# A change to a kernel

A Trainium2 kernel in raw Bass for eight cores. Each change is traced through the code before it is run; then its result is given, and at the end why.

## The inputs

From the reference program:

~~~python
D_MODEL = 1024
BATCH = 8
SEQ = 2048
DEPTH = 4
GRID_W = 64
CTX_LEN = 256
HEAD_DIM = 64
MIX_HALF = D_MODEL // 2
N_Q_HEADS = MIX_HALF // HEAD_DIM
KV_GROUP = 4
N_KV_HEADS = N_Q_HEADS // KV_GROUP
WINDOW = 128
ATTN_BLOCK = 128
AX_DIM = HEAD_DIM // 2
ROPE_BASE = 10000.0
POOL_WIDTH = MIX_HALF
POOL_WINDOWS = (2, 4, 8, 16)
N_POOL_GROUPS = len(POOL_WINDOWS)
POOL_GROUP = POOL_WIDTH // N_POOL_GROUPS
CONV_WIDTH = 31
MLP_HIDDEN = 4 * D_MODEL
Q_WIDTH = N_Q_HEADS * HEAD_DIM
KV_WIDTH = N_KV_HEADS * HEAD_DIM
IN_WIDTH = POOL_WIDTH + Q_WIDTH + 2 * KV_WIDTH
N_EVEN = (DEPTH + 1) // 2
N_ODD = DEPTH // 2
NORM_EPS = 1e-6
NEG_LOGIT = -1e30
kernel_name = 'hybrid_pool_swa_conformer_dit'
def setup_inputs(seed: int = 0) -> dict:
    key = jax.random.key(seed)
    ks = jax.random.split(key, 24)
    f32 = jnp.float32
    D = D_MODEL
    def nrm(k, shape, s):
        return jax.random.normal(k, shape, f32) * s
    return {
        'x': nrm(ks[0], (BATCH, SEQ, D), 1.0),
        'c': nrm(ks[1], (BATCH, D), 1.0),
        'ctx': nrm(ks[2], (BATCH, CTX_LEN, D), 1.0),
        'c_ctx': nrm(ks[3], (D,), 1.0),
        'w_mod': nrm(ks[4], (DEPTH, D, 6 * D), 0.5 * D ** -0.5),
        'b_mod': nrm(ks[5], (DEPTH, 6 * D), 0.02),
        'norm1_g': 1.0 + nrm(ks[6], (DEPTH, D), 0.02),
        'norm2_g': 1.0 + nrm(ks[7], (DEPTH, D), 0.02),
        'mix_w_in': nrm(ks[8], (N_EVEN, D, IN_WIDTH), D ** -0.5),
        'pool_w': nrm(ks[9], (N_EVEN, N_POOL_GROUPS, POOL_GROUP, POOL_GROUP), POOL_GROUP ** -0.5),
        'pool_scale': 1.0 + nrm(ks[10], (N_EVEN, POOL_WIDTH), 0.02),
        'attn_sink': nrm(ks[11], (N_EVEN, N_Q_HEADS), 0.5),
        'mix_w_out': nrm(ks[12], (N_EVEN, POOL_WIDTH + Q_WIDTH, D), (POOL_WIDTH + Q_WIDTH) ** -0.5),
        'conv_w_pw1': nrm(ks[13], (N_ODD, D, 2 * D), D ** -0.5),
        'conv_w_dw': nrm(ks[14], (N_ODD, CONV_WIDTH, D), CONV_WIDTH ** -0.5),
        'conv_b_dw': nrm(ks[15], (N_ODD, D), 0.02),
        'conv_ln_g': 1.0 + nrm(ks[16], (N_ODD, D), 0.02),
        'conv_ln_b': nrm(ks[17], (N_ODD, D), 0.02),
        'conv_w_pw2': nrm(ks[18], (N_ODD, D, D), D ** -0.5),
        'mlp_w1': nrm(ks[19], (DEPTH, D, MLP_HIDDEN), D ** -0.5),
        'mlp_w2': nrm(ks[20], (DEPTH, MLP_HIDDEN, D), MLP_HIDDEN ** -0.5),
        'final_g': 1.0 + nrm(ks[21], (D,), 0.02),
    }
~~~

## The kernel

This version passes the check below. Parts that the changes do not touch are left out, as marked.

~~~python
import numpy as np
from contextlib import ExitStack
import concourse.bass as bass
import concourse.mybir as mybir
from concourse.bass_utils import run_bass_kernel_spmd
F32 = mybir.dt.float32
BF16 = mybir.dt.bfloat16
ALU = mybir.AluOpType
AF = mybir.ActivationFunctionType
D = 1024
S = 2048
L = 256
NT = S + L
DEPTH = 4
EVB = -300
# ... lines 16 to 19 left out
CONVW = 31
HALF = 15
GL = 32
GC = GL + S + 64
GW = GC + L + 32
# ... lines 25 to 32 left out
class Sched:
# ... lines 34 to 38 left out
            self.E[n] = Eng(n, stack.enter_context(nc.semaphore("s_" + n)))
# ... lines 40 to 47 left out
    def _deps(self, eng, reads, writes):
        deps = {}
        def add(e, c):
# ... lines 51 to 80 left out
            eng.q.append(("wait", e.sem, c))
# ... lines 82 to 192 left out
        self.parts = parts
        self.size = size
        self.view = view
        self.slot = None
# ... lines 197 to 202 left out
    def k(self, i=0):
        return (self, i)
    def keys(self):
        return [(self, i) for i in range(self.parts)]
# ... lines 207 to 282 left out
class Rec:
# ... lines 284 to 291 left out
    def add(self, eng, emit, reads, writes, cost, dma=None, table=None, bias=0, soft=(), hold=(), pieces=1):
# ... lines 293 to 298 left out
        o.cost = cost
        o.dma = dma
        o.pieces = pieces
# ... lines 302 to 321 left out
        for s_ in soft:
# ... lines 323 to 388 left out
    def schedule(self):
# ... lines 390 to 474 left out
        while done < len(ops) or ev:
# ... lines 476 to 531 left out
            for o in batch:
                if o is None:
                    continue
                if type(o) is list:
                    for vb in o[0].bufs:
                        vb.left -= 1
                        if vb.left == 0:
                            for j in range(vb.size):
                                vb.pool.free[vb.slot + j] = True
# ... lines 541 to 546 left out
                if type(o) is tuple and len(o) == 3:
                    dqs[0 if o[0].eng == "sp" else 1].append(o)
# ... lines 549 to 558 left out
                for s_ in o.succ:
                    s_.npred -= 1
                    lat = LATPE if (o.eng != "pe" and s_.eng == "pe") else 0.0
                    s_.ready = max(s_.ready, now + lat)
                    if s_.npred == 0:
                        seq += 1
                        if s_.ready <= now + 1e-9:
                            for vb in s_.bufs:
                                vb.hot = True
                            heap_push(ready[s_.eng], (s_.prio, s_.i))
# ... lines 569 to 576 stand in the diff
    return GL + t0 if t0 < S else GC + t0 - S
def build(info=None):
    due = None
    best = None
    for _ in range(PASSES):
        got = {}
        _build(got, due, True)
        if best is None or got["total"] < best[0]:
            best = (got["total"], due)
        due = got["due"]
    return _build(info, best[1], False)
def _build(info, due, dry):
    nc = bass.Bass("TRN2", target_bir_lowering=False, dynamic_dma_scratch_size=4096)
    dt_in = {}
    def din(name, shape):
        dt_in[name] = nc.dram_tensor(name, list(shape), F32, kind="ExternalInput").ap()
        return dt_in[name]
    xp = din("xp", [128, 8 * NT])
    vecd = din("vecp", [128, sum(n for _, n in VEC_LAYOUT)])
    w_mod = din("w_mod", [DEPTH * 12, 128, 4096])
    w_kv = din("w_kv", [2, 128, 2048])
    w_q = din("w_q", [2, 128, 4096])
    w_u = din("w_u", [2, 128, 4096])
# ... lines 600 to 614 stand in the diff
        X = [SB("X%d" % t, [128, 8, TN[t]], F32) for t in range(5)]
        H = [SB("H%d" % t, [128, 8, TN[t]], BF16) for t in range(5)]
        WR = [SB("wr%d" % i, [128, 4096], BF16) for i in range(NSLOT)]
        nvec = sum(n for _, n in VEC_LAYOUT)
        VEC = SB("VEC", [128, nvec], F32)
        MODV2 = [SB("MODV%d" % i, [128, 96], F32) for i in range(2)]
        AB2 = [SB("AB%d" % i, [128, 64], F32) for i in range(2)]
        SC = SB("SC", [128, 16], BF16)
# ... lines 623 to 633 stand in the diff
        CMEAN = CONSTB[:, 544:672]
        CSQ = CONSTB[:, 672:800]
        voff = {}
        o_ = 0
        for nm, n in VEC_LAYOUT:
            voff[nm] = o_
            o_ += n
        def vec(nm, a, b):
            return VEC[:, voff[nm] + a: voff[nm] + b]
# ... lines 643 to 649 left out
        class Layout:
            def __init__(self, top=False):
                self.lo = 0
                self.hi = ARENA_W - GLOBAL_W
                self.top = top
                self.mine = []
            def pool(self, name, count, words, reserve=1, strict=False):
                slots = []
                for _ in range(count):
                    if self.top:
                        self.hi -= words
                        slots.append((self.hi, self.hi + words))
                    else:
                        slots.append((self.lo, self.lo + words))
                        self.lo += words
                assert self.lo <= self.hi, ("arena", name, self.lo, self.hi)
                p = Pool(name, slots, min(reserve, count - 1), strict)
                for i, (a, b) in enumerate(slots):
                    for (q, j, c, d) in arena_live:
                        if c < b and a < d and q not in self.mine:
                            p.blockers[i].append((q, j))
                for i, (a, b) in enumerate(slots):
                    arena_live.append((p, i, a, b))
                self.mine.append(p)
                R.pools.append(p)
                return p
        GLOBAL_W = 0
        NF, NB = 6, 3
# ... lines 678 to 680 left out
        f_p = gl.pool("f", NF, 512, 1)
# ... lines 682 to 687 left out
        def buf(pool, name, view, parts=1):
            return VBuf(pool, name, parts, 1, view)
# ... lines 690 to 741 left out
        def c_dve(n, kind="tt"):
            if kind == "stt":
                return (n + 124) / 960.0
            if kind == "2x":
                return (n / 2 + 66) / 960.0
            return (n + 66) / 960.0
        def ACT(func, f, reads, writes, n, ptr=0, soft=(), bias=0):
            tab = {"Exp": "exp", "Ln": "exp", "Sigmoid": "sig", "Silu": "silu", "Tanh": "silu"}.get(func)
            fn = {"Exp": AF.Exp, "Ln": AF.Ln, "Silu": AF.Silu, "Tanh": AF.Tanh, "Copy": AF.Copy, "Sigmoid": AF.Sigmoid,
                  "Identity": AF.Identity, "Square": AF.Square, "Relu": AF.Relu}[func]
            def emit(Sd):
                out, in_, kw = f()
                Sd.op("act", "activation", (out, in_, fn), kw, phys(reads), phys(writes))
            return R.add("act", emit, reads, writes, c_act(n, ptr), table=tab, soft=soft, bias=bias)
        def DVE(meth, f, reads, writes, cost, eng="dve", bias=0, hold=()):
            def emit(Sd):
                Sd.op(eng, meth, f(), None, phys(reads), phys(writes))
            return R.add(eng, emit, reads, writes, cost, bias=bias, hold=hold)
        def PE(f, reads, writes, cost, bias=0, hold=(), dst=()):
            def emit(Sd):
                lst = f()
                n_ = len(lst)
                for i_, (out, lhsT, rhs, st_, sp_, rd, wr) in enumerate(lst):
                    Sd.mm(out, lhsT, rhs, st_, sp_, phys(rd), phys(wr), i_ == n_ - 1)
            return R.add("pe", emit, reads, writes, cost, bias=bias, hold=hold, soft=R.after(dst))
        def DMA(q, chan, f, reads, writes, nbytes, cost=None, soft=(), bias=0, pieces=1):
            def emit(Sd):
                ch = chan() if callable(chan) else chan
                Sd.dmas(q, Sd.chan(ch), f(), phys(reads), phys(writes))
            return R.add(q, emit, reads, writes, cost if cost is not None else (0.55 if q == "pool" else 0.4), dma=nbytes, soft=soft, bias=bias, pieces=pieces)
        MMC = 0.2157
        def slab(src, cols=4096):
            vb = VBuf(wpool, "w", 1, 1, "w")
            step = cols // WSPLIT
            DMA("pool", lambda: "w%d" % vb.slot, lambda: [(vb.ap[:, i * step:(i + 1) * step], src[:, i * step:(i + 1) * step]) for i in range(WSPLIT)],
                [], vb.keys(), 128 * cols * 4, cost=0.52 * WSPLIT, pieces=WSPLIT)
            return vb
        def hk(t):
            return [k for c in range(8) for k in hc_(t, c)]
        def hc_(t, c):
            return [("H", t, c)] if c < 4 else [("H", t, c, b) for b in range(TN[t] // 128)]
        def hq(t, nl):
            return [("H", t, c, nl) for c in range(4, 8)]
# ... lines 785 to 791 stand in the diff
        ACT("Silu", lambda: (SC[:, :], vec("cvec", 0, 16), {}), VK, [("sc",)], 16)
        def load_x(t, after=()):
            DMA("sp", "x%d" % t, lambda: [(X[t][:, :, :], xp[:, 8 * T0[t]:8 * (T0[t] + TN[t])].rearrange("p (c n) -> p c n", c=8))],
                list(after), [("X", t, c) for c in range(8)], 128 * 8 * TN[t] * 4)
        def mod_slab(l, j, bias=0):
            lb = l % 2
            w = slab(w_mod[l * 12 + j])
            pb = ps("pmod")
            def f():
                lst = []
                wv = w.ap.rearrange("p (k n) -> p k n", k=8)
                for jj in range(4):
                    for k in range(8):
                        lst.append((pb.ap[:, jj * 2:jj * 2 + 2], wv[:, k, jj * 128:(jj + 1) * 128], SC[:, k * 2:k * 2 + 2], k == 0, k == 7,
                                    w.keys() + [("sc",)], pb.keys()))
                return lst
            PE(f, w.keys() + [("sc",)], pb.keys(), 32 * 0.025)
            mv = MODV2[lb][:, :].rearrange("p (j s) -> p j s", s=2)
            bm = vec("bmod", l * 48, (l + 1) * 48)
            DVE("tensor_tensor", lambda: (mv[:, 4 * j:4 * j + 4, :], pb.ap[:, 0:8].rearrange("p (j s) -> p j s", s=2),
                                          bm[:, 4 * j:4 * j + 4].unsqueeze(2).broadcast_to([128, 4, 2]), ALU.add),
                pb.keys() + VK, [("modv", lb, j)], 0.2)
            nrm = {3: 0, 9: 1}.get(j)
            if nrm is not None:
                g = vec("n1g" if nrm == 0 else "n2g", l * 8, (l + 1) * 8)
# ... lines 817 to 821 left out
                sh = mv[:, (3 * nrm) * 8:(3 * nrm + 1) * 8, :]
                for s_ in range(2):
                    DVE("scalar_tensor_tensor", lambda s_=s_: (ab[:, nrm, 0, :, s_], scv[:, :, s_], 1.0, g, ALU.add, ALU.mult),
# ... lines 825 to 829 left out
        def gate(l, which, c, s_):
            q = ((3 * which + 2) * 8 + c) * 2 + s_
            return MODV2[l % 2][:, q:q + 1]
# ... lines 833 to 836 left out
        def rstd_chain(pa, n, comb, func_out):
            pass
        def norm(t, l, nrm):
            n = TN[t]
            s_ = 1 if t == 4 else 0
            for c2 in range(4):
                ACT("Square", lambda c2=c2: (H[t][:, 2 * c2:2 * c2 + 2, :], X[t][:, 2 * c2:2 * c2 + 2, :], {}),
                    [("X", t, 2 * c2), ("X", t, 2 * c2 + 1)], hc_(t, 2 * c2) + hc_(t, 2 * c2 + 1), 2 * n)
            pa = ps("pst", parts=4, zone=1)
            def f():
                return [(pa.ap[32 * (c % 4):32 * (c % 4) + 32, 0:n], ONES[:, :], H[t][:, c, :], c < 4, c >= 4,
                         hc_(t, c) + [("ones",)], [pa.k(c % 4)]) for c in range(8)]
            PE(f, hk(t) + [("ones",)], pa.keys(), 0.55 * n / 512)
            hi = buf(b_p, "hi", "bf")
            s2 = buf(b_p, "s2", "bf")
            ACT("Copy", lambda: (hi.ap[:, 0:n], pa.ap[:, 0:n], {}), pa.keys(), hi.keys(), n, bias=EVB)
            DVE("scalar_tensor_tensor", lambda: (s2.ap[:, 0:n], hi.ap[:, 0:n], vec("negm", 0, 1), pa.ap[:, 0:n], ALU.mult, ALU.add),
                hi.keys() + pa.keys() + VK, s2.keys(), c_dve(n, "stt"), bias=EVB)
            pb = ps("prs")
            PE(lambda: [(pb.ap[:, 0:n], COMB, s2.ap[:, 0:n], True, True, s2.keys() + CK, pb.keys())], s2.keys() + CK, pb.keys(), MMC * n / 512)
            rst = buf(f_p, "rst", "f")
            ACT("Ln", lambda: (rst.ap[:, 0:n], pb.ap[:, 0:n], {"bias": EPST[:, 0:1], "scale": 1.0}), pb.keys() + [("eps",)], rst.keys(), n, 1)
            ACT("Exp", lambda: (rst.ap[:, 0:n], rst.ap[:, 0:n], {"scale": -0.5}), rst.keys(), rst.keys(), n)
            for c in range(8):
                tm = buf(f_p, "tmp", "f")
                if l is None:
                    DVE("scalar_tensor_tensor", lambda c=c, tm=tm: (tm.ap[:, 0:n], X[t][:, c, :], vec("fing", c, c + 1), rst.ap[:, 0:n], ALU.mult, ALU.mult),
                        [("X", t, c)] + rst.keys() + VK, tm.keys(), c_dve(n, "stt"))
                    DMA("sp", lambda tm=tm: "o%d" % tm.slot, lambda c=c, tm=tm: [(outp[:, 8 * T0[t] + c * n:8 * T0[t] + (c + 1) * n], tm.ap[:, 0:n])],
                        tm.keys(), [("out", t, c)], 128 * n * 4)
                else:
                    DVE("scalar_tensor_tensor", lambda c=c, tm=tm: (tm.ap[:, 0:n], X[t][:, c, :], abv(l, nrm, 0, c, s_), rst.ap[:, 0:n], ALU.mult, ALU.mult),
# ... lines 869 to 875 stand in the diff
                pb = ps("po")
                sl = slabs_[oc // 4]
                def f(oc=oc, pb=pb, sl=sl):
                    wv = sl.ap.rearrange("p (k n) -> p k n", k=8)
# ... lines 880 to 886 stand in the diff
            hid_p = lay.pool("hid", 3, 1024)
            last_l = l == DEPTH - 1
            for e_ in range(8):
                wa = slab(w1[l * 8 + e_])
                wb = slab(w2[l * 8 + e_])
                hids = {}
                def stage1(t):
                    n = TN[t]
                    hb = buf(hid_p, "hid", "bf", parts=4)
                    hids[t] = hb
                    for hc in range(4):
                        pb = ps("ph")
                        def f(hc=hc, pb=pb, wa=wa):
                            wv = wa.ap.rearrange("p (k n) -> p k n", k=8)
                            return [(pb.ap[:, 0:n], wv[:, k, hc * 128:(hc + 1) * 128], H[t][:, k, :], k == 0, k == 7,
                                     wa.keys() + hc_(t, k), pb.keys()) for k in range(8)]
                        r = buf(f_p, "rb", "f")
                        PE(f, wa.keys() + hk(t), pb.keys(), 8 * MMC * n / 512, hold=[hb, r])
                        ACT("Relu", lambda pb=pb, r=r: (r.ap[:, 0:n], pb.ap[:, 0:n], {}), pb.keys(), r.keys(), n, bias=EVB)
                        DVE("tensor_tensor", lambda hc=hc, r=r: (hb.ap[:, hc * 512:hc * 512 + n], r.ap[:, 0:n], r.ap[:, 0:n], ALU.mult),
                            r.keys(), [hb.k(hc)], c_dve(n), bias=EVB)
                def stage2(t):
                    n = TN[t]
                    s_ = 1 if t == 4 else 0
                    hb = hids[t]
                    for oc in range(8):
                        pb = ps("pm")
                        def f(oc=oc, pb=pb, wb=wb):
                            wv = wb.ap.rearrange("p (k n) -> p k n", k=4)
                            return [(pb.ap[:, 0:n], wv[:, kk, oc * 128:(oc + 1) * 128], hb.ap[:, kk * 512:kk * 512 + n], kk == 0, kk == 3,
                                     wb.keys() + [hb.k(kk)], pb.keys()) for kk in range(4)]
                        PE(f, wb.keys() + hb.keys(), pb.keys(), 4 * MMC * n / 512)
                        DVE("scalar_tensor_tensor", lambda oc=oc, pb=pb: (X[t][:, oc, :], pb.ap[:, 0:n], gate(l, 1, oc, s_), X[t][:, oc, :], ALU.mult, ALU.add),
# ... lines 920 to 936 left out
        def even_mixer(l, upd, pre=None):
            i2 = l // 2
            lay = Layout()
# ... lines 940 to 980 left out
            def proj(t, full):
# ... lines 982 to 997 left out
                for b in range(nb):
                    pv = ps("pv")
# ... lines 1000 to 1005 left out
                    def fu(b=b, pu=pu, pv=pv):
                        wv = kv.ap[:, 0:2048].rearrange("p (k n) -> p k n", k=8)
                        wuv = wu.ap.rearrange("p (k n) -> p k n", k=8)
                        lst = []
# ... lines 1010 to 1015 left out
                    rd = hk(t) + kv.keys() + (wu.keys() if full else [])
# ... lines 1017 to 1089 left out
            def poolmix(t):
# ... lines 1091 to 1094 left out
                for g4 in range(4):
                    pdd = ps("pdd")
                    def f(g4=g4, pdd=pdd):
                        lst = []
# ... lines 1099 to 1133 left out
            if first:
# ... lines 1135 to 1137 left out
                load_x(3, [("X", 1, 0)])
# ... lines 1139 to 1141 left out
            wo = [slab(w_out[i2 * 2]), slab(w_out[i2 * 2 + 1])]
# ... lines 1143 to 1158 left out
            poolmix(3)
            if upd:
                out(4)
            out(0)
            att(2)
            out(1)
            att(3)
            out(2)
            out(3)
# ... lines 1168 to 1188 stand in the diff
                n = TN[t]
                for c in range(8):
                    cc = c % 2
                    sl = P1[c // 2]
                    pa = ps("pa")
                    pg = ps("pg")
                    sg = buf(f_p, "sig", "f")
                    g = buf(c_p, "gst", "bf")
                    for (colo, pb) in ((256 + cc * 128, pg), (cc * 128, pa)):
                        def f(colo=colo, pb=pb, sl=sl):
                            wv = sl.ap.rearrange("p (k n) -> p k n", k=8)
                            return [(pb.ap[:, 0:n], wv[:, k, colo:colo + 128], H[t][:, k, :], k == 0, k == 7,
# ... lines 1201 to 1209 stand in the diff
                gr = buf(grep_p, "grep", "bf")
                if t == 4:
# ... lines 1212 to 1252 stand in the diff
                DVE("scalar_tensor_tensor", lambda: (s2.ap[:, 0:n], hi.ap[:, 0:n], vec("negm", 0, 1), pst.ap[:, 0:n], ALU.mult, ALU.add),
                    hi.keys() + pst.keys() + VK, s2.keys(), c_dve(n, "stt"), bias=EVB)
                pm = ps("pmean")
                pq = ps("psq")
                PE(lambda: [(pm.ap[:, 0:n], CMEAN, s2.ap[:, 0:n], True, True, s2.keys() + CK, pm.keys()),
                            (pq.ap[:, 0:n], CSQ, s2.ap[:, 0:n], True, True, s2.keys() + CK, pq.keys())],
                   s2.keys() + CK, pm.keys() + pq.keys(), 2 * MMC * n / 512)
                m = buf(f_p, "mean", "f")
                v = buf(f_p, "var", "f")
                ACT("Copy", lambda: (m.ap[:, 0:n], pm.ap[:, 0:n], {}), pm.keys(), m.keys(), n, bias=EVB)
                DVE("tensor_tensor", lambda: (v.ap[:, 0:n], m.ap[:, 0:n], m.ap[:, 0:n], ALU.mult), m.keys(), v.keys(), c_dve(n), bias=EVB)
                DVE("scalar_tensor_tensor", lambda: (v.ap[:, 0:n], v.ap[:, 0:n], -1.0, pq.ap[:, 0:n], ALU.mult, ALU.add), v.keys() + pq.keys(), v.keys(), c_dve(n, "stt"), bias=EVB)
                DVE("tensor_scalar_max", lambda: (v.ap[:, 0:n], v.ap[:, 0:n], 0.0), v.keys(), v.keys(), c_dve(n, "2x"), bias=EVB)
                ACT("Ln", lambda: (v.ap[:, 0:n], v.ap[:, 0:n], {"bias": EPST[:, 0:1], "scale": 1.0}), v.keys() + [("eps",)], v.keys(), n, 1)
# ... lines 1267 to 1276 stand in the diff
                yfs = []
                for c in range(8):
# ... lines 1279 to 1285 stand in the diff
                glu(4)
            glu(0)
            for c in range(8):
                build_dg(c)
            if has4:
                dwln(4)
            glu(1)
            dwln(0)
# ... lines 1294 to 1296 left out
            W2 = [slab(pw2[i2 * 2]), slab(pw2[i2 * 2 + 1])]
# ... lines 1298 to 1305 left out
        ORD = [4, 0, 1, 2, 3]
        load_x(4)
        mod_slab(0, 0)
        mod_slab(0, 1)
        load_x(0, [("modv", 0, 1)])
        mod_slab(0, 2)
        mod_slab(0, 3)
        norm(4, 0, 0)
        norm(0, 0, 0)
# ... lines 1315 to 1322 stand in the diff
        for l in range(DEPTH):
            upd = l < 2
            tiles = ORD if upd else ORD[1:]
            if l % 2 == 0:
                even_mixer(l, upd, pre0 if l == 0 else None)
            else:
                conv_mixer(l, tiles)
            if l == 0:
                gpad()
            mlp(l, tiles, None)
# ... lines 1333 to 1345 left out
        for o in order:
            for (vb, s_) in o.allocs:
                vb.slot = s_
                bind(Sd, vb)
            o.emit(Sd)
        for nm, ch in Sd.chans.items():
            if nm[0] == "o":
                Sd.E["sp"].q.append(("wait", ch.sem, ch.count))
        with nc.Block() as block:
            Sd.flush(block)
    return nc
def _chunkT(v):
# ... lines 1358 to 1364 stand in the diff
    for g, w in enumerate((2, 4, 8, 16)):
        lo = np.clip(t - w // 2, 0, Sx)
        hi = np.clip(t + w - w // 2, 0, Sx)
        cntv = (hi - lo).astype(np.float32)
        M = np.zeros((Sx, Sx), np.float32)
        for to in range(Sx):
            M[lo[to]:hi[to], to] = np.float32(1.0) / cntv[to]
            M[to, to] -= 1.0
# ... lines 1373 to 1378 left out
    bands = np.ascontiguousarray(bands.reshape(20, 128, 128).transpose(1, 0, 2).reshape(128, 20 * 128))
    j = np.arange(128)[:, None]
    q = np.arange(128)[None, :]
    m0 = (j >= q).astype(np.float32)
    m1 = (j <= q).astype(np.float32)
    masks = np.concatenate([m0, m1], axis=1)
    inv = (10000.0 ** (-np.arange(0, 32, 2, dtype=np.float32) / np.float32(32))).astype(np.float32)
    tt = np.arange(S)
    row = (tt // 64).astype(np.float32)
    col = (tt % 64).astype(np.float32)
    rc = np.ones((128, NT), np.float32)
    rs = np.zeros((128, NT), np.float32)
    for p in range(128):
# ... lines 1392 to 1395 left out
        rc[p, :S] = np.cos(ang.astype(np.float32))
        sn = np.sin(ang.astype(np.float32))
        rs[p, :S] = -sn if r < 16 else sn
    pidx = np.arange(128)
    dd = pidx % 64
    pp = (pidx // 64) * 64 + (dd // 32) * 32 + np.where(dd % 32 < 16, dd % 32 + 16, dd % 32 - 16)
    perm = np.zeros((128, 128), np.float32)
    perm[pp, pidx] = 1.0
    rs = np.ascontiguousarray(rs[pp, :])
# ... lines 1405 to 1413 stand in the diff
    w = np.asarray(w, np.float32)
    return w.reshape(nk, 128, ncol).transpose(1, 0, 2).reshape(128, nk * ncol)
def _prep_shared(inp):
    f = lambda a: np.ascontiguousarray(np.asarray(a, np.float32))
    sh = {}
    wm = f(inp["w_mod"])
    sh["w_mod"] = np.stack([_rows(wm[l][:, j * 512:(j + 1) * 512], 8, 512) for l in range(DEPTH) for j in range(12)])
    sh["bmod"] = np.concatenate([_chunkT(inp["b_mod"][l]) for l in range(DEPTH)], axis=1)
    sh["n1g"] = np.concatenate([_chunkT(inp["norm1_g"][l]) for l in range(DEPTH)], axis=1)
    sh["n2g"] = np.concatenate([_chunkT(inp["norm2_g"][l]) for l in range(DEPTH)], axis=1)
    d = np.arange(64)
    kcols = np.concatenate([1024 + g * 64 + d for g in range(2)])
    vcols = np.arange(1152, 1280)
    qcols = np.concatenate([np.concatenate([512 + (g * 4 + c) * 64 + d for g in range(2)]) for c in range(4)])
    wi = f(inp["mix_w_in"])
    kvc = np.concatenate([kcols, vcols])
    sh["w_kv"] = np.stack([_rows(wi[i][:, kvc], 8, 256) for i in range(2)])
    sh["w_q"] = np.stack([_rows(wi[i][:, qcols], 8, 512) for i in range(2)])
    sh["w_u"] = np.stack([_rows(wi[i][:, 0:512], 8, 512) for i in range(2)])
    pw = f(inp["pool_w"])
    sh["pool_w"] = np.stack([pw[i].transpose(1, 0, 2).reshape(128, 512) for i in range(2)])
    sh["pscale"] = np.concatenate([_chunkT(inp["pool_scale"][i]) for i in range(2)], axis=1)
    p = np.arange(128)
    sh["sinkc"] = np.concatenate([np.stack([np.asarray(inp["attn_sink"], np.float32)[i][(p // 64) * 4 + c] for c in range(4)], axis=1)
                                  for i in range(2)], axis=1).astype(np.float32)
    arows = np.concatenate([np.concatenate([512 + (g * 4 + c) * 64 + d for g in range(2)]) for c in range(4)])
    rows = np.concatenate([np.arange(512), arows])
    wo = f(inp["mix_w_out"])[:, rows, :]
# ... lines 1442 to 1456 stand in the diff
    m2 = f(inp["mlp_w2"])
    sh["w1"] = np.stack([_rows(m1[l][:, e * 512:(e + 1) * 512], 8, 512) for l in range(DEPTH) for e in range(8)])
    sh["w2"] = np.stack([_rows(m2[l][e * 512:(e + 1) * 512, :], 4, 1024) for l in range(DEPTH) for e in range(8)])
    sh["fing"] = _chunkT(inp["final_g"])
    constb, bands, rope, negm = _consts()
    sh["bands"] = bands
    sh["constb"] = constb
    sh["ropet"] = rope
    sh["negm"] = negm
    return {k: np.ascontiguousarray(v, dtype=np.float32) for k, v in sh.items()}
def _pack_vec(sh, cv):
    m = {k: v for k, v in sh.items() if k not in [nm for nm, _ in VEC_LAYOUT]}
    m["vecp"] = np.ascontiguousarray(np.concatenate([cv if nm == "cvec" else sh[nm] for nm, _ in VEC_LAYOUT], axis=1), dtype=np.float32)
    return m
def run(inputs, cores=8):
    x = np.asarray(inputs["x"], np.float32)
    ctx = np.asarray(inputs["ctx"], np.float32)
    c = np.asarray(inputs["c"], np.float32)
    c_ctx = np.asarray(inputs["c_ctx"], np.float32)
    sh = _prep_shared(inputs)
    in_maps = []
    for b in range(cores):
        cv = np.stack([_chunkT(c[b]), _chunkT(c_ctx)], axis=2).reshape(128, 16)
        m = _pack_vec(sh, cv)
        xt = np.concatenate([x[b].T, ctx[b].T], axis=1)
        m["xp"] = np.ascontiguousarray(np.concatenate([_rows(xt[:, T0[t]:T0[t] + TN[t]], 8, TN[t]) for t in range(5)], axis=1))
# ... lines 1483 to 1486 left out
    for r in res.results:
        o = np.asarray(r["outp"]).reshape(128, 4, 8, 512)
        outs.append(np.ascontiguousarray(o.transpose(1, 3, 2, 0).reshape(S, D)))
    return np.stack(outs, axis=0).astype(np.float32)
def kernel(**inputs):
    return run(inputs)
~~~

## The check

Each version is built for the chip and then run in the instruction-level simulator with its race detector on. The run must end, and the outputs must be finite and agree with the reference within bounds. A version can fail by a data race, a semaphore race, a deadlock, NaN or inf, wrong values, a read of memory that it has not written, or a refusal by the build. The simulator fills memory that was never written with NaN and refuses most reads of bytes that still belong to an earlier tile.

## Change 1, to the kernel above

~~~diff
--- before.py
+++ after.py
@@ -569,8 +569,8 @@
                         else:
                             heap_push(ev, (s_.ready, seq, (s_,)))
         return order, now, busy
-VEC_LAYOUT = [("n1g", 32), ("n2g", 32), ("bmod", 192), ("pscale", 8), ("sinkc", 8), ("bdw", 16),
-              ("lng", 16), ("lnb", 16), ("fing", 8), ("cvec", 16), ("negm", 1)]
+VEC_LAYOUT = [("n1g", 32), ("n2g", 32), ("bmod", 192), ("pscale", 8), ("sinkc", 8), ("bdw", 32),
+              ("lng", 32), ("lnb", 32), ("fing", 8), ("cvec", 16), ("negm", 1)]
 TN = [512, 512, 512, 512, 256]
 T0 = [0, 512, 1024, 1536, 2048]
 def gcol(t0):
@@ -600,15 +600,16 @@
     pool_w = din("pool_w", [2, 128, 512])
     w_out = din("w_out", [4, 128, 4096])
     pw1 = din("pw1", [8, 128, 4096])
-    dwT = din("dwT", [128, 512])
+    dwT = din("dwT", [128, 1024])
     pw2 = din("pw2", [4, 128, 4096])
     w1 = din("w1", [DEPTH * 8, 128, 4096])
     w2 = din("w2", [DEPTH * 8, 128, 4096])
-    constd = din("constb", [128, 800])
+    constd = din("constb", [128, 864])
     bandd = din("bands", [128, 2560])
     ropet = din("ropet", [128, 2 * S])
     outp = nc.dram_tensor("outp", [128, 8 * S], F32, kind="ExternalOutput").ap()
-    gscr = nc.dram_tensor("gscr", [D, GW], BF16).ap()
+    gscr = nc.dram_tensor("gscr", [8, 2, 128, GW // 2], BF16).ap()
+    tscr = nc.dram_tensor("tscr", [5, 8, 65536], BF16).ap()
     with ExitStack() as st:
         def SB(name, shape, dt):
             return st.enter_context(nc.sbuf_tensor(name, shape, dt))
@@ -623,11 +624,12 @@
         ONES = SB("ONES", [128, 32], BF16)
         ONE1 = SB("ONE1", [128, 64], BF16)
         EPST = SB("EPST", [128, 1], F32)
-        CONSTB = SB("CONSTB", [128, 800], BF16)
-        ARENA_W = 17200
+        CONSTB = SB("CONSTB", [128, 864], BF16)
+        ARENA_W = 17120
         ART = SB("ARENA", [128, ARENA_W], F32)
         PSB = st.enter_context(nc.psum_tensor("ps", [128, 4096], F32))
-        IDB = CONSTB[:, 0:32]
+        IDB = CONSTB[:, 0:16]
+        EVOD = [CONSTB[:, 800:832], CONSTB[:, 832:864]]
         MSK = CONSTB[:, 32:288].rearrange("p (a b) -> p a b", a=2)
         PRM = CONSTB[:, 288:416]
         COMB = CONSTB[:, 416:544]
@@ -785,7 +787,7 @@
         VK = [("vec",)]
         CK = [("const",)]
         DMA("sp", "const", lambda: [(VEC[:, :], vecd)], [], VK, 128 * nvec * 4)
-        DMA("pool", "constb", lambda: [(CONSTB[:, :], constd)], [], CK, 128 * 800 * 4)
+        DMA("pool", "constb", lambda: [(CONSTB[:, :], constd)], [], CK, 128 * 864 * 4)
         DVE("memset", lambda: (ONES[:, :], 1.0 / 1024.0), [], [("ones",)], 0.1)
         DVE("memset", lambda: (ONE1[:, :], 1.0), [], [("one1",)], 0.1)
         DVE("memset", lambda: (EPST[:, :], EPS), [], [("eps",)], 0.1)
@@ -869,7 +871,7 @@
                         [("X", t, c)] + rst.keys() + abkeys(l, nrm, s_), tm.keys(), c_dve(n, "stt"))
                     ACT("Identity", lambda c=c, tm=tm: (H[t][:, c, :], tm.ap[:, 0:n], {"bias": abv(l, nrm, 1, c, s_), "scale": 1.0}),
                         tm.keys() + abkeys(l, nrm, s_), hc_(t, c), n, 1)
-        def proj_out(slabs_, t, l):
+        def proj_out(slabs_, t, l, split=False):
             n = TN[t]
             s_ = 1 if t == 4 else 0
             for oc in range(8):
@@ -880,7 +882,13 @@
                     return [(pb.ap[:, 0:n], wv[:, k, (oc % 4) * 128:(oc % 4 + 1) * 128], H[t][:, k, :], k == 0, k == 7,
                              sl.keys() + hc_(t, k), pb.keys()) for k in range(8)]
                 PE(f, sl.keys() + hk(t), pb.keys(), 8 * MMC * n / 512)
-                DVE("scalar_tensor_tensor", lambda oc=oc, pb=pb: (X[t][:, oc, :], pb.ap[:, 0:n], gate(l, 0, oc, s_), X[t][:, oc, :], ALU.mult, ALU.add),
+                def fx(oc=oc, pb=pb):
+                    xv, pv = X[t][:, oc, :], pb.ap[:, 0:n]
+                    if split:
+                        xv = xv.rearrange("q (n p) -> q p n", p=2)
+                        pv = pv.rearrange("q (p n) -> q p n", p=2)
+                    return (xv, pv, gate(l, 0, oc, s_), xv, ALU.mult, ALU.add)
+                DVE("scalar_tensor_tensor", fx,
                     pb.keys() + gkeys(l, 0) + [("X", t, oc)], [("X", t, oc)], c_dve(n, "stt"), bias=EVB)
         def mlp(l, tiles, hook):
             lay = Layout(top=True)
@@ -1168,21 +1176,20 @@
         def conv_mixer(l, tiles):
             i2 = l // 2
             lay = Layout()
-            GRW = 540
+            GRW = 268
             NG = 3
             y_p = lay.pool("y", 8, 512, 7, True)
-            dwt_p = lay.pool("dwt", 1, 256)
             c_p = lay.pool("c", 6, 256, 5, True)
-            grep_p = lay.pool("grep", NG, 2 * GRW)
+            grep_p = lay.pool("grep", NG, 4 * GRW)
             dgw_p = lay.pool("dgw", 8, 512)
-            dwt = buf(dwt_p, "dwt", "f")
-            DMA("sp", "dwt", lambda: [(dwt.ap[:, 0:256], dwT[:, i2 * 256:(i2 + 1) * 256])], [], dwt.keys(), 128 * 256 * 4)
+            dwt = buf(f_p, "dwt", "f")
+            DMA("sp", "dwt", lambda: [(dwt.ap[:, 0:512], dwT[:, i2 * 512:(i2 + 1) * 512])], [], dwt.keys(), 128 * 512 * 4)
             dg = [buf(dgw_p, "dgw", "bf") for _ in range(8)]
             def build_dg(c):
                 def f():
                     d4 = dwt.ap.rearrange("p (c x) -> p c x", c=8)
-                    return (dg[c].ap.rearrange("p (x m) -> p x m", m=32), IDB.unsqueeze(1).broadcast_to([128, 32, 32]),
-                            d4[:, c, :].unsqueeze(2).broadcast_to([128, 32, 32]), ALU.mult)
+                    return (dg[c].ap.rearrange("p (x m h) -> p x m h", m=16, h=2), IDB.unsqueeze(1).unsqueeze(3).broadcast_to([128, 32, 16, 2]),
+                            d4[:, c, :].rearrange("p (x h) -> p x h", h=2).unsqueeze(2).broadcast_to([128, 32, 16, 2]), ALU.mult)
                 DVE("tensor_tensor", f, CK + dwt.keys(), dg[c].keys(), 1.15)
             P1 = [slab(pw1[i2 * 4 + i]) for i in range(4)]
             def glu(t):
@@ -1201,9 +1208,12 @@
                                      sl.keys() + hc_(t, k), pb.keys()) for k in range(8)]
                         PE(f, sl.keys() + hk(t), pb.keys(), 8 * MMC * n / 512, hold=[sg, g])
                     ACT("Tanh", lambda sg=sg, pg=pg: (sg.ap[:, 0:n], pg.ap[:, 0:n], {"scale": 0.5}), pg.keys(), sg.keys(), n, bias=EVB)
-                    DVE("scalar_tensor_tensor", lambda sg=sg, pa=pa, g=g: (g.ap[:, 0:n], sg.ap[:, 0:n], 1.0, pa.ap[:, 0:n], ALU.add, ALU.mult),
+                    DVE("scalar_tensor_tensor", lambda sg=sg, pa=pa, g=g: (g.ap[:, 0:n].rearrange("q (p n) -> q n p", p=2), sg.ap[:, 0:n].rearrange("q (n p) -> q n p", p=2), 1.0,
+                                                                              pa.ap[:, 0:n].rearrange("q (n p) -> q n p", p=2), ALU.add, ALU.mult),
                         pa.keys() + sg.keys(), g.keys(), c_dve(n, "stt"), bias=EVB)
-                    DMA("sp", lambda g=g: "g%d" % g.slot, lambda c=c, g=g: [(gscr[c * 128:(c + 1) * 128, gcol(T0[t]):gcol(T0[t]) + n], g.ap[:, 0:n])],
+                    DMA("sp", lambda g=g: "g%d" % g.slot, lambda c=c, g=g: [(bass.AP(tensor=gscr.tensor, offset=c * 256 * (GW // 2) + gcol(T0[t]) // 2 - 1,
+                                                                                    ap=[[GW // 2, 128], [128 * (GW // 2) + 1, 2], [1, n // 2]]),
+                                                                            g.ap[:, 0:n].rearrange("q (p n) -> q p n", p=2))],
                         g.keys(), [("Gd", c, t)], 128 * n * 2)
             def chunk(t, c, pst, ys, yfs):
                 n = TN[t]
@@ -1212,41 +1222,43 @@
                     rd = [("Gd", c, 4)]
                 else:
                     rd = [("Gd", c, tj) for tj in range(max(0, t - 1), min(3, t + 1) + 1)]
-                w = n + 28
-                q0 = gcol(T0[t]) - HALF
+                nh = n // 2
+                w = nh + 12
                 def fl():
-                    gv = gr.ap.rearrange("p (j x) -> p j x", j=4)
-                    return [(gv[32 * s4:32 * s4 + 32, :, 0:w],
-                             gscr[c * 128:(c + 1) * 128, q0 + s4:q0 + s4 + w].rearrange("(j m) t -> m j t", j=4)) for s4 in range(4)]
-                DMA("sp", lambda: "gr%d" % gr.slot, fl, rd + [("gpad",)], gr.keys(), 128 * 4 * w * 2, cost=1.85, pieces=4)
+                    gv = gr.ap.rearrange("p (j x) -> p j x", j=8)
+                    e0 = (gcol(T0[t]) - HALF - 1) // 2
+                    return [(gv[32 * a:32 * a + 32, :, 0:w],
+                             gscr[c, :, :, e0 + a:e0 + a + w].rearrange("h (m j) t -> (h m) j t", j=8)) for a in range(4)]
+                DMA("sp", lambda: "gr%d" % gr.slot, fl, rd + [("gpad",)], gr.keys(), 128 * 8 * w * 2, cost=1.85, pieces=4)
                 py = ps("py", parts=1)
                 def f():
-                    gv = gr.ap.rearrange("p (j x) -> p j x", j=4)
-                    d4 = dg[c].ap.rearrange("p (j r m) -> p j r m", j=4, m=32)
+                    gv = gr.ap.rearrange("p (j x) -> p j x", j=8)
+                    d4 = dg[c].ap.rearrange("p (j r m) -> p j r m", j=8, m=32)
                     lst = []
-                    for r in range(8):
-                        for j in range(4):
-                            lst.append((py.ap[32 * j:32 * j + 32, 0:n], d4[:, j, r, :], gv[:, j, 4 * r:4 * r + n], r == 0, r == 7,
-                                        dg[c].keys() + gr.keys(), py.keys()))
+                    for x in range(2):
+                        for r in range(4):
+                            for j in range(4):
+                                lst.append((py.ap[32 * j:32 * j + 32, x * nh:(x + 1) * nh], d4[:, 4 * x + j, r, :], gv[:, 4 * x + j, 4 * r:4 * r + nh], r == 0, r == 3,
+                                            dg[c].keys() + gr.keys(), py.keys()))
                     return lst
-                y = buf(y_p, "y", "f")
-                PE(f, dg[c].keys() + gr.keys(), py.keys(), 8 * 0.216 * n / 512)
+                y = buf(y_p, "y", "f", parts=2)
+                PE(f, dg[c].keys() + gr.keys(), py.keys(), max(0.87 * n / 512, 0.8))
                 yf = buf(c_p, "ybf", "bf")
                 yq = buf(c_p, "ysq", "bf")
-                bd = vec("bdw", i2 * 8 + c, i2 * 8 + c + 1)
-                ACT("Identity", lambda: (y.ap[:, 0:n], py.ap[:, 0:n], {"bias": bd, "scale": 1.0}), py.keys() + VK, y.keys(), n, 1, bias=EVB)
+                for x in range(2):
+                    bd = vec("bdw", (i2 * 8 + c) * 2 + x, (i2 * 8 + c) * 2 + x + 1)
+                    ACT("Identity", lambda x=x, bd=bd: (y.ap[:, x * nh:(x + 1) * nh], py.ap[:, x * nh:(x + 1) * nh], {"bias": bd, "scale": 1.0}), py.keys() + VK, [y.k(x)], nh, 1, bias=EVB)
                 ACT("Square", lambda: (yq.ap[:, 0:n], y.ap[:, 0:n], {}), y.keys(), yq.keys(), n)
                 DVE("tensor_copy", lambda: (yf.ap[:, 0:n], y.ap[:, 0:n]), y.keys(), yf.keys(), c_dve(n, "2x"))
                 ys.append(y)
                 yfs.append((yf, yq))
-                if c % 2 == 1:
-                    (f0, q0_), (f1, q1_) = yfs[c - 1], yfs[c]
-                    def fst():
-                        return [(pst.ap[32 * i:32 * i + 32, 0:n], ONES[:, :], b_.ap[:, 0:n], c == 1, c == 7,
-                                 [("ones",)] + b_.keys(), [pst.k(i)]) for i, b_ in enumerate((f0, q0_, f1, q1_))]
-                    PE(fst, [("ones",)] + f0.keys() + q0_.keys() + f1.keys() + q1_.keys(), pst.keys(), 0.23 * n / 512)
+                def fst():
+                    return [(pst.ap[32 * i:32 * i + 32, 0:nh], EVOD[i % 2], b_.ap[:, x * nh:(x + 1) * nh], c == 0 and x == 0, c == 7 and x == 1,
+                             CK + b_.keys(), [pst.k(i)]) for x in range(2) for i, b_ in enumerate((yf, yf, yq, yq))]
+                PE(fst, CK + yf.keys() + yq.keys(), pst.keys(), 0.23 * n / 512)
             def ln(t, pst, ys):
-                n = TN[t]
+                nt = TN[t]
+                n = nt // 2
                 hi = buf(b_p, "hi", "bf")
                 s2 = buf(b_p, "s2", "bf")
                 ACT("Copy", lambda: (hi.ap[:, 0:n], pst.ap[:, 0:n], {}), pst.keys(), hi.keys(), n, bias=EVB)
@@ -1267,10 +1279,21 @@
                 ACT("Exp", lambda: (v.ap[:, 0:n], v.ap[:, 0:n], {"scale": -0.5}), v.keys(), v.keys(), n)
                 for c in range(8):
                     y = ys[c]
-                    DVE("tensor_tensor", lambda y=y: (y.ap[:, 0:n], y.ap[:, 0:n], m.ap[:, 0:n], ALU.subtract), y.keys() + m.keys(), y.keys(), c_dve(n))
-                    DVE("tensor_tensor", lambda y=y: (y.ap[:, 0:n], y.ap[:, 0:n], v.ap[:, 0:n], ALU.mult), y.keys() + v.keys(), y.keys(), c_dve(n))
-                    ACT("Silu", lambda y=y, c=c: (H[t][:, c, :], y.ap[:, 0:n], {"bias": vec("lnb", i2 * 8 + c, i2 * 8 + c + 1), "scale": vec("lng", i2 * 8 + c, i2 * 8 + c + 1)}),
-                        y.keys() + VK, hc_(t, c), n, 2)
+                    T = buf(c_p, "T", "bf", parts=2)
+                    def bc(z):
+                        return z.ap[:, 0:n].unsqueeze(1).broadcast_to([128, 2, n])
+                    def yv(y):
+                        return y.ap[:, 0:nt].rearrange("q (x n) -> q x n", x=2)
+                    DVE("tensor_tensor", lambda y=y: (yv(y), yv(y), bc(m), ALU.subtract), y.keys() + m.keys(), y.keys(), c_dve(nt))
+                    DVE("tensor_tensor", lambda y=y: (yv(y), yv(y), bc(v), ALU.mult), y.keys() + v.keys(), y.keys(), c_dve(nt))
+                    for x in range(2):
+                        q = (i2 * 8 + c) * 2 + x
+                        ACT("Silu", lambda y=y, x=x, q=q, T=T: (T.ap[:, x * n:(x + 1) * n], y.ap[:, x * n:(x + 1) * n], {"bias": vec("lnb", q, q + 1), "scale": vec("lng", q, q + 1)}),
+                            [y.k(x)] + VK, [T.k(x)], n, 1)
+                    DMA("sp", lambda T=T: "t%d" % T.slot, lambda T=T, c=c: [(tscr[t, c, 0:128 * nt].rearrange("(x q n) -> q x n", x=2, q=128), T.ap[:, 0:nt].rearrange("q (x n) -> q x n", x=2))],
+                        T.keys(), [("Td", t, c)], 128 * nt * 2)
+                    DMA("sp", "h%d" % (c % 4), lambda c=c: [(H[t][:, c, :], tscr[t, c, 0:128 * nt].rearrange("(q n) -> q n", q=128))],
+                        [("Td", t, c)], hc_(t, c), 128 * nt * 2)
             def dwln(t):
                 pst = ps("pstat", parts=4, zone=1)
                 ys = []
@@ -1279,7 +1302,7 @@
                     chunk(t, c, pst, ys, yfs)
                 ln(t, pst, ys)
             def out(t):
-                proj_out(W2, t, l)
+                proj_out(W2, t, l, True)
                 norm(t, l, 1)
             has4 = 4 in tiles
             if has4:
@@ -1315,8 +1338,9 @@
         def gpad():
             zb = buf(f_p, "zero", "bf")
             DVE("memset", lambda: (zb.ap[:, 0:512], 0.0), [], zb.keys(), 0.5)
-            DMA("sp", "gpad", lambda: [(gscr[:, a:b].rearrange("(c p) t -> p c t", p=128), zb.ap[:, 0:512].rearrange("p (c t) -> p c t", c=8)[:, :, 0:b - a])
-                                       for (a, b) in ((0, GL), (GL + S, GC), (GC + L, GW))], zb.keys() + [("X", 3, 7)], [("gpad",)], 3000000, cost=15.0)
+            DMA("sp", "gpad", lambda: [(gscr[:, h, :, a:b].rearrange("c p t -> p c t"), zb.ap[:, 0:512].rearrange("p (c t) -> p c t", c=8)[:, :, 0:b - a])
+                                       for h in range(2)
+                                       for (a, b) in ((0, GL // 2 - 1 + h), ((GL + S) // 2 - 1 + h, GC // 2 - 1 + h), ((GC + L) // 2 - 1 + h, GW // 2))], zb.keys() + [("X", 3, 7)], [("gpad",)], 3000000, cost=15.0)
         def pre0():
             mod_slab(0, 4)
             mod_slab(0, 5)
@@ -1358,7 +1382,8 @@
     v = np.asarray(v, np.float32).reshape(-1, 128)
     return np.ascontiguousarray(v.T)
 def _consts():
-    ident = np.tile(np.eye(32, dtype=np.float32), (4, 1)) * np.float32(0.5)
+    ident = np.concatenate([np.tile(np.eye(16, dtype=np.float32), (8, 1)) * np.float32(0.5), np.zeros((128, 16), np.float32)], axis=1)
+    par = np.arange(128)[None, :] % 2
     bands = np.zeros((4, 5, 128, 128), np.float32)
     Sx = 384
     t = np.arange(Sx)
@@ -1405,9 +1430,10 @@
     rope = np.concatenate([np.concatenate([rc[:, T0[t_]:T0[t_] + TN[t_]], rs[:, T0[t_]:T0[t_] + TN[t_]]], axis=1) for t_ in range(4)], axis=1)
     quad = (np.arange(128) // 32)
     comb = np.full((128, 128), 1.0 / 16, np.float32)
-    cmean = np.where((quad % 2 == 0)[:, None], np.float32(1.0 / 16), np.float32(0)) * np.ones((1, 128), np.float32)
-    csq = np.where((quad % 2 == 1)[:, None], np.float32(1.0 / 16), np.float32(0)) * np.ones((1, 128), np.float32)
-    constb = np.concatenate([ident, masks, perm, comb, cmean, csq], axis=1).astype(np.float32)
+    cmean = np.where(quad[:, None] == par, np.float32(1.0 / 16), np.float32(0))
+    csq = np.where(quad[:, None] == 2 + par, np.float32(1.0 / 16), np.float32(0))
+    evod = np.concatenate([np.where(np.arange(128)[:, None] % 2 == q_, np.float32(1.0 / 1024), np.float32(0)) * np.ones((1, 32), np.float32) for q_ in range(2)], axis=1)
+    constb = np.concatenate([ident, masks, perm, comb, cmean, csq, evod], axis=1).astype(np.float32)
     negm = np.where(np.arange(128) % 32 < 16, 0.0, -1.0).astype(np.float32)[:, None]
     return constb, bands, rope, negm
 def _rows(w, nk, ncol):
@@ -1442,15 +1468,27 @@
     sh["w_out"] = np.stack([_rows(wo[i][:, h * 512:(h + 1) * 512], 8, 512) for i in range(2) for h in range(2)])
     pcols = np.concatenate([np.concatenate([np.arange(2 * s_ * 128, 2 * s_ * 128 + 256), np.arange(1024 + 2 * s_ * 128, 1024 + 2 * s_ * 128 + 256)])
                             for s_ in range(4)])
+    pin = np.arange(128)
+    pcols = pcols.reshape(16, 128)[:, 16 * (pin % 8) + pin // 8].reshape(-1)
     p1 = f(inp["conv_w_pw1"])[:, :, pcols]
     sh["pw1"] = np.stack([_rows(p1[i][:, h * 512:(h + 1) * 512], 8, 512) for i in range(2) for h in range(4)])
     dw = np.asarray(inp["conv_w_dw"], np.float32)
-    dw4 = np.zeros((2, 32, D), np.float32)
-    dw4[:, :CONVW] = dw
-    sh["dwT"] = np.concatenate([dw4[i].reshape(8, 4, 8, 4, 32).transpose(1, 4, 2, 3, 0).reshape(128, 256) for i in range(2)], axis=1)
-    sh["bdw"] = np.concatenate([_chunkT(inp["conv_b_dw"][i]) for i in range(2)], axis=1)
-    sh["lng"] = np.concatenate([_chunkT(inp["conv_ln_g"][i]) for i in range(2)], axis=1)
-    sh["lnb"] = np.concatenate([_chunkT(inp["conv_ln_b"][i]) for i in range(2)], axis=1)
+    pt = np.arange(128)
+    sft = 2 * (pt // 32) + 1 - (pt % 32) // 16
+    dwt = np.zeros((2, 128, 8, 8, 4, 2), np.float32)
+    for q_ in range(128):
+        for r in range(4):
+            for ph in range(2):
+                tap = 8 * r + sft[q_] - ph
+                if 0 <= tap < CONVW:
+                    dwt[:, q_, :, :, r, ph] = dw[:, tap, :].reshape(2, 8, 8, 16)[:, :, :, q_ % 16]
+    sh["dwT"] = np.concatenate([dwt[i].reshape(128, 512) for i in range(2)], axis=1)
+    def _half(v):
+        v = np.asarray(v, np.float32).reshape(8, 2, 64)
+        return np.ascontiguousarray(np.repeat(v, 2, axis=2).reshape(16, 128).T)
+    sh["bdw"] = np.concatenate([_half(inp["conv_b_dw"][i]) for i in range(2)], axis=1)
+    sh["lng"] = np.concatenate([_half(inp["conv_ln_g"][i]) for i in range(2)], axis=1)
+    sh["lnb"] = np.concatenate([_half(inp["conv_ln_b"][i]) for i in range(2)], axis=1)
     p2 = f(inp["conv_w_pw2"])
     sh["pw2"] = np.stack([_rows(p2[i][:, h * 512:(h + 1) * 512], 8, 512) for i in range(2) for h in range(2)])
     m1 = f(inp["mlp_w1"])
~~~

### Trace

1. Hunks in order.
 - `VEC_LAYOUT`: bdw, lng, lnb go from 16 to 32 columns.
 - `dwT` is 1024 wide and `constd` 864; `gscr` becomes [8,2,128,GW//2]; `tscr` is new.
 - `CONSTB` is 864, `ARENA_W` 17120, `IDB` 16 columns, `EVOD` new.
 - `proj_out` gains `split`.
 - `conv_mixer`: `dwt` moves to `f_p`, `grep` slots change, `build_dg` is 4-D, `glu` stores by parity.
 - `chunk`: 8-row gather, py in two halves, statistics through `EVOD`.
 - `ln`: half width, `T` from `c_p`, store to `tscr` on "t%d", load into `H` on "h%d".
 - `gpad` makes six pads; host constants and weights are permuted.

2. Space, in bytes per partition. VEC grows 48 fp32 = 192 B and CONSTB 64 bf16 = 128 B, 320 B in all; the arena loses 80 words = 320 B. Conv pools: 8·512 + 6·256 + 3·1072 + 8·512 = 12944 words against 13224 before, so 280 fewer for 80 lost. The other layouts' sums are partly in left-out lines.

3. Parity store. GW = 2432, so a row is 1216. For tile 0, gcol = 32: parity p starts at 16-1+p. Even G=2i lies at e=i-1, odd G=2i+1 at e=i. The `glu` write `"q (p n) -> q n p"` against inputs `"q (n p) -> q n p"` puts time 2n+p at column p·nh+n. The DMA's step `128 * (GW // 2) + 1` reaches the other parity block one element on. It agrees.

4. Are all gathered elements written? Pads for h are [0,15+h), [1039+h,1071+h), [1199+h,1216). Tile 3's data ends at 783+h+256 = 1039+h; the context covers [1071+h,1199+h). Reads: tile 0 covers e 8..278, tile 1 starts at 272-8 = 264, tile 3 ends at 776+3+267 = 1046, tile 4 covers 1064..1206. Each is data or pad, and `rd` names the neighbouring tiles and `gpad`. The widest pad is 32 of the 64 zero columns. No unwritten byte is read.

5. Gather shape: `"h (m j) t -> (h m) j t"` merges since 16·8·1216 = 128·1216. Partition 32a+16h+m holds row 8m+j. Host columns `16 * (pin % 8) + pin // 8` put channel 16j+m at that row. The matmul's last column is 12+256 = 268 = GRW.

6. Are the taps right? With e = gcol/2-8+a+4r+n, h=0 gives G = gcol-14+2a+8r+2n, and output 2n+ph needs gcol+2n+ph+tap-15, so tap = 8r+2a+1-ph. For h=1 it is 8r+2a-ph. `sft` is 2a+1-h, and tap = 8r+sft-ph matches both. Tap -1 and tap 31 are left at zero. The 0.5 of the tanh form stays in `ident`.

7. `build_dg`: the slot gives 1024 bf16 = 32·16·2; `dwt.ap` has 512 fp32, so c=8 leaves 64 = 32·2, in the host's (j, r, ph) order. The operands have three free dims, which the Trainium skill's `s3s3d3_tt` layout of three 3-D patterns admits, since partitions are carried separately (SBUF page). Output partition is 32j+2m+ph.

8. PSUM: in `py`, x=0 finishes r=0..3 in all four quadrants before x=1 starts at r=0. Does that second start lose x=0? The Trainium skill's PSUM page says a start clears bits, not data, and no later matmul touches x=0's columns. It holds. In `pst`, x=0 of c=0 starts each quadrant once, and all later ones accumulate; every matmul covers the same nh columns.

9. Statistics: quadrants 0 and 1 hold even and odd means, 2 and 3 the squares. `cmean` picks `quad == par` and `csq` `quad == 2 + par`. Rows below 16 carry the bf16 rounding inside s2, the others the remainder, scaled by 1/16 as before. Constants sum to 32+256+128·4+64 = 864. `EVOD` lies at 800..864. Even rows total 64 channels over 2 halves and 8 chunks, 1024.

10. Vectors: `_half` repeats each of 64 channels twice, so partition 2ch+ph, column 2c+x. Indices `(i2 * 8 + c) * 2 + x` reach 31. Good.

11. Return to channel layout: the store places (x,q,n) at x·128n+q·n, with q = 2ch+ph. Reading rows of 2n puts channel 64x+ch on its partition, with free order (ph,n). `proj_out` with `split` maps PSUM `(p n)` onto X `(n p)`, so time is restored before `norm` overwrites H. The "Td" key orders load after store, as the DMA page demands. Tile 4 uses 32768 of 65536 elements.

12. Pools: `dwt` in `f_p` is released after eight `build_dg` calls, with other f slots remaining. `T` enters `c_p`, strict, six slots. T's release needs only its store; it does not wait on a later allocation in printed lines. The allocator's strict rule is left out, so a cycle cannot be shown.

13. Semaphores: "t%d" follows the slot, so a reused slot's writer waits for the earlier store. "h%d" uses `c % 4`: the loads for c=0 and c=4 share h0. Does anything order the second issue after the first completion? c=4's load waits for Td(t,4) and for earlier readers of H(t,4); neither implies load 0 has landed. The Trainium skill's DMA page warns that two DMAs in flight on one semaphore can meet a wait early. `Sd.mm` takes `hc_(t, k)` per matmul, so a wait for the c=0 count is possible while c=4 flies. Whether `Sd.dmas` makes the queue wait for its channel's previous count lies in left-out lines 82 to 192. The other visible channels are ordered by slot reuse and do not reveal it.

14. Weighing. Layout, taps, pads, PSUM groups and constants all agree by count. The riskiest new access is the shared "h" channel; its closing line would be in `Sched.dmas`, which is not printed. The choice of four channels for eight chunks fits a helper that serialises reuse, but does not prove it. The forecast is a pass, with a semaphore race as the main alternative.

Verdict before the run: it passes the check (chance of passing: 66 in 100).

### Result

The version failed with a semaphore race.

~~~text
SemaphoreRace: PE (I-7732) waits for semaphore $140 c_h3 >= 112, which can be met by SP (I-25199) (incremented it to 112) and also by SP (I-25202) (incremented it to 128): on hardware the wait may pass after either.
~~~

## Trying a fix

Step 13 found this fault. On c_h3, SP I-25199 makes 112 and SP I-25202 makes 128, likely tile 2's loads for c=3 and c=7; PE I-7732 waits for 112. Each load must read its channel predecessor's key, across tiles and layers too.

~~~diff
--- before.py
+++ after.py
@@ -1174,4 +1174,5 @@
             out(2)
             out(3)
+        hlast = {}
         def conv_mixer(l, tiles):
             i2 = l // 2
@@ -1294,5 +1295,6 @@
                         T.keys(), [("Td", t, c)], 128 * nt * 2)
                     DMA("sp", "h%d" % (c % 4), lambda c=c: [(H[t][:, c, :], tscr[t, c, 0:128 * nt].rearrange("(q n) -> q n", q=128))],
-                        [("Td", t, c)], hc_(t, c), 128 * nt * 2)
+                        [("Td", t, c)] + hlast.get(c % 4, []), hc_(t, c) + [("Hl", t, c)], 128 * nt * 2)
+                    hlast[c % 4] = [("Hl", t, c)]
             def dwln(t):
                 pst = ps("pstat", parts=4, zone=1)
~~~

Each load now reads a key that the previous load on its channel wrote, so SP should wait for that load's full count before issuing the next, and 128 follows 112. The edges all point backward in program order, so they add no cycle, and no memory or semaphore is added. The remaining risks are another unordered channel, such as dwt across layers, a changed schedule, and wrong values that the race hid. Chance of passing: 80 in 100.

The patched version passed the check.

The run confirms that linking each load to its channel predecessor through `("Hl", t, c)` clears the race; the patched version was not run on a chip. It cures the fault and gives up overlap of two loads on one channel. "Each load must read" is too strong: any order that makes SP wait for the previous load's completion would do. That a read key yields this wait rested on left-out lines. The link across layers was not tested alone.

## Why change 1 failed

For a wait for at least a count, with equal DMA increments as on c_h3 here, a later increment is safe only when it is ordered after the wait or after the increments that the wait counted. Before the change, the `Silu` on ACT wrote `H` directly, with no load channel. A chip could be harmed: by the Trainium skill's DMA page, two DMAs in flight on one semaphore can fill the count together, so PE may read stale `H` rows.

The trace in hindsight. Step 13 found the place and asked the right question, then left it to `Sd.dmas`. Step 14 let the choice of four channels count for a serialising helper, which assumes a wait that no printed line shows. The printed names gave that no support: `"g%d" % g.slot`, `"gr%d" % gr.slot` and `"o%d" % tm.slot` follow a slot, so slot reuse orders them whether or not the helper does. The `c % 4` name has no such order.

Step 13's remark that the other visible channels are ordered by slot reuse is too wide: `"dwt"` is a fixed name that both conv layers use. The patched version leaves it as it is and passed.

Step 13's line that a reused `T` slot's writer waits for the earlier store is sound. Step 12 left the `c_p` pool open, since the allocator's strict rule is not printed. The patched version keeps `T` in that pool and passed, so in its schedule the pool does not deadlock.

To carry over. When a new DMA channel is named by an index and not by a buffer slot, list what orders each issue after the previous one's completion, or after the waits that counted it. If a wait counts the earlier issue but not the later one, and the later one has neither order, count it as a semaphore race.
